# Scheduling of the layer-1 modulation chain among the hooks of the odd layer's q/k/v projections

A Trainium2 kernel in Tile, reviewed for correctness before it was run.

## The reference

~~~python
import jax, jax.numpy as jnp
from jax import lax
import numpy as np
D_MODEL = 1024
BATCH = 1
SEQ = 1024
DEPTH = 2
GRID_W = 64
CTX_LEN = 256
N_FOURIER_GROUPS = 4
FOURIER_GROUP_DIM = D_MODEL // 8
FOURIER_WIDTH = N_FOURIER_GROUPS * FOURIER_GROUP_DIM
N_SGU_HEADS = 4
SGU_HEAD_DIM = D_MODEL // 8
SGU_WIDTH = N_SGU_HEADS * SGU_HEAD_DIM
CHUNK = 128
EVEN_IN_WIDTH = FOURIER_WIDTH + 2 * SGU_WIDTH
EVEN_OUT_WIDTH = FOURIER_WIDTH + SGU_WIDTH
NA_HEADS = 16
NA_HEAD_DIM = D_MODEL // NA_HEADS
WIN_H = 8
WIN_W = 16
D_FF = 2816
CONV_W = 3
N_MOD = 6
EPS = 1e-6
NEG_INF = -1e30
N_EVEN = (DEPTH + 1) // 2
N_ODD = DEPTH // 2
kernel_name = "hybrid_fourier_sgu_natten_dit"
def rms_norm(x, g=None):
    xf = x.astype(jnp.float32)
    y = xf * lax.rsqrt(jnp.mean(xf * xf, axis=-1, keepdims=True) + EPS)
    if g is not None:
        y = y * g.astype(jnp.float32)
    return y.astype(x.dtype)
def modulate(x, g, shift, scale):
    return rms_norm(x, g) * (1 + scale) + shift
def fourier_mix(f):
    y = jnp.fft.fftn(f.astype(jnp.float32), axes=(1, 3), norm="ortho").real
    return y.astype(f.dtype)
def chunk_sgu(u, v, w_s, b_s):
    B_, L, G, C = v.shape
    vc = rms_norm(v).reshape(B_, L // CHUNK, CHUNK, G, C)
    s = jnp.einsum('gpq,bnqgc->bnpgc', w_s, vc) + b_s.T[None, None, :, :, None]
    return u * s.reshape(B_, L, G, C)
def even_mixer(h, w_in, w_s, b_s, w_out):
    B_, L, _ = h.shape
    p = h @ w_in
    f = p[..., :FOURIER_WIDTH].reshape(B_, L, N_FOURIER_GROUPS, FOURIER_GROUP_DIM)
    uv = jax.nn.gelu(p[..., FOURIER_WIDTH:])
    u = uv[..., :SGU_WIDTH].reshape(B_, L, N_SGU_HEADS, SGU_HEAD_DIM)
    v = uv[..., SGU_WIDTH:].reshape(B_, L, N_SGU_HEADS, SGU_HEAD_DIM)
    a = fourier_mix(f).reshape(B_, L, FOURIER_WIDTH)
    b = chunk_sgu(u, v, w_s, b_s).reshape(B_, L, SGU_WIDTH)
    return jnp.concatenate([a, b], axis=-1) @ w_out
def _heads(t):
    B_, L, _ = t.shape
    return t.reshape(B_, L, NA_HEADS, NA_HEAD_DIM).transpose(0, 2, 1, 3)
def _merge(o):
    B_, H, L, d = o.shape
    return o.transpose(0, 2, 1, 3).reshape(B_, L, H * d)
def qkv_heads(h, w_qkv, q_g, k_g):
    q, k, v = jnp.split(h @ w_qkv, 3, axis=-1)
    return rms_norm(_heads(q), q_g), rms_norm(_heads(k), k_g), _heads(v)
def neighbourhood_attention(q, k, v, k_c, v_c, rpb):
    B_, H, L, d = q.shape
    rows = L // GRID_W
    kh = min(WIN_H, rows)
    r = jnp.arange(rows)
    row_start = jnp.clip(r - kh // 2, 0, rows - kh)
    row_idx = row_start[:, None] + jnp.arange(kh)[None, :]
    col = jnp.arange(GRID_W)
    col_start = jnp.clip(col - WIN_W // 2, 0, GRID_W - WIN_W)
    col_mask = (col[None, :] >= col_start[:, None]) & (col[None, :] < col_start[:, None] + WIN_W)
    dr = row_idx - r[:, None] + (WIN_H - 1)
    dc = jnp.clip(col[None, :] - col[:, None] + (WIN_W - 1), 0, 2 * WIN_W - 2)
    bias = rpb[:, dr][:, :, :, dc].transpose(0, 1, 3, 2, 4)
    scale = d ** -0.5
    qg = q.reshape(B_, H, rows, GRID_W, d)
    kg = k.reshape(B_, H, rows, GRID_W, d)[:, :, row_idx]
    vg = v.reshape(B_, H, rows, GRID_W, d)[:, :, row_idx]
    s_loc = jnp.einsum('bhrqd,bhrikd->bhrqik', qg, kg).astype(jnp.float32) * scale + bias
    s_loc = jnp.where(col_mask[:, None, :], s_loc, NEG_INF)
    s_ctx = jnp.einsum('bhrqd,bhcd->bhrqc', qg, k_c).astype(jnp.float32) * scale
    n_loc = kh * GRID_W
    s = jnp.concatenate([s_loc.reshape(B_, H, rows, GRID_W, n_loc), s_ctx], axis=-1)
    p = jax.nn.softmax(s, axis=-1).astype(v.dtype)
    p_loc = p[..., :n_loc].reshape(B_, H, rows, GRID_W, kh, GRID_W)
    p_ctx = p[..., n_loc:]
    o = jnp.einsum('bhrqik,bhrikd->bhrqd', p_loc, vg) + jnp.einsum('bhrqc,bhcd->bhrqd', p_ctx, v_c)
    return o.reshape(B_, H, L, d)
def context_attention(q_c, k_c, v_c):
    s = jnp.einsum('bhqd,bhkd->bhqk', q_c, k_c).astype(jnp.float32) * (q_c.shape[-1] ** -0.5)
    p = jax.nn.softmax(s, axis=-1).astype(v_c.dtype)
    return jnp.einsum('bhqk,bhkd->bhqd', p, v_c)
def conv_ffn(h, w_up, conv_w, conv_b, w_down):
    L = h.shape[1]
    a = h @ w_up
    gate, val = a[..., :D_FF], a[..., D_FF:]
    gp = jnp.pad(gate, ((0, 0), (CONV_W // 2, CONV_W // 2), (0, 0)))
    g = gp[:, 0:L] * conv_w[0] + gp[:, 1:1 + L] * conv_w[1] + gp[:, 2:2 + L] * conv_w[2] + conv_b
    return (jax.nn.silu(g) * val) @ w_down
def setup_inputs(seed: int = 0) -> dict:
    key = jax.random.key(seed)
    ks = jax.random.split(key, 24)
    nrm = jax.random.normal
    D = D_MODEL
    return {
        "x": nrm(ks[0], (BATCH, SEQ, D), jnp.float32),
        "c": nrm(ks[1], (BATCH, D), jnp.float32),
        "ctx": nrm(ks[2], (BATCH, CTX_LEN, D), jnp.float32),
        "c_ctx": nrm(ks[3], (D,), jnp.float32),
        "norm1_g": 1.0 + 0.1 * nrm(ks[4], (DEPTH, D), jnp.float32),
        "norm2_g": 1.0 + 0.1 * nrm(ks[5], (DEPTH, D), jnp.float32),
        "ada_w": 0.5 * D ** -0.5 * nrm(ks[6], (DEPTH, D, N_MOD * D), jnp.float32),
        "ada_b": 0.02 * nrm(ks[7], (DEPTH, N_MOD * D), jnp.float32),
        "even_w_in": D ** -0.5 * nrm(ks[8], (N_EVEN, D, EVEN_IN_WIDTH), jnp.float32),
        "even_w_s": CHUNK ** -0.5 * nrm(ks[9], (N_EVEN, N_SGU_HEADS, CHUNK, CHUNK), jnp.float32),
        "even_b_s": 1.0 + 0.1 * nrm(ks[10], (N_EVEN, N_SGU_HEADS, CHUNK), jnp.float32),
        "even_w_out": EVEN_OUT_WIDTH ** -0.5 * nrm(ks[11], (N_EVEN, EVEN_OUT_WIDTH, D), jnp.float32),
        "odd_w_qkv": D ** -0.5 * nrm(ks[12], (N_ODD, D, 3 * D), jnp.float32),
        "odd_q_g": 1.0 + 0.1 * nrm(ks[13], (N_ODD, NA_HEAD_DIM), jnp.float32),
        "odd_k_g": 1.0 + 0.1 * nrm(ks[14], (N_ODD, NA_HEAD_DIM), jnp.float32),
        "odd_rpb": 0.1 * nrm(ks[15], (N_ODD, NA_HEADS, 2 * WIN_H - 1, 2 * WIN_W - 1), jnp.float32),
        "odd_w_o": D ** -0.5 * nrm(ks[16], (N_ODD, D, D), jnp.float32),
        "ffn_w_up": D ** -0.5 * nrm(ks[17], (DEPTH, D, 2 * D_FF), jnp.float32),
        "ffn_conv_w": CONV_W ** -0.5 * nrm(ks[18], (DEPTH, CONV_W, D_FF), jnp.float32),
        "ffn_conv_b": 0.02 * nrm(ks[19], (DEPTH, D_FF), jnp.float32),
        "ffn_w_down": D_FF ** -0.5 * nrm(ks[20], (DEPTH, D_FF, D), jnp.float32),
    }
def reference(x, c, ctx, c_ctx, norm1_g, norm2_g, ada_w, ada_b, even_w_in, even_w_s, even_b_s, even_w_out,
              odd_w_qkv, odd_q_g, odd_k_g, odd_rpb, odd_w_o, ffn_w_up, ffn_conv_w, ffn_conv_b, ffn_w_down):
    s_lat = jax.nn.silu(c)
    s_ctx = jax.nn.silu(c_ctx)
    for layer in range(DEPTH):
        last = layer == DEPTH - 1
        i = layer // 2
        mod = (s_lat @ ada_w[layer] + ada_b[layer])[:, None, :]
        mod_c = s_ctx @ ada_w[layer] + ada_b[layer]
        sh1, sc1, g1, sh2, sc2, g2 = jnp.split(mod, N_MOD, axis=-1)
        csh1, csc1, cg1, csh2, csc2, cg2 = jnp.split(mod_c, N_MOD, axis=-1)
        h = modulate(x, norm1_g[layer], sh1, sc1)
        h_c = modulate(ctx, norm1_g[layer], csh1, csc1)
        if layer % 2 == 0:
            y = even_mixer(h, even_w_in[i], even_w_s[i], even_b_s[i], even_w_out[i])
            if not last:
                y_c = even_mixer(h_c, even_w_in[i], even_w_s[i], even_b_s[i], even_w_out[i])
        else:
            q, k, v = qkv_heads(h, odd_w_qkv[i], odd_q_g[i], odd_k_g[i])
            q_c, k_c, v_c = qkv_heads(h_c, odd_w_qkv[i], odd_q_g[i], odd_k_g[i])
            y = _merge(neighbourhood_attention(q, k, v, k_c, v_c, odd_rpb[i])) @ odd_w_o[i]
            if not last:
                y_c = _merge(context_attention(q_c, k_c, v_c)) @ odd_w_o[i]
        x = x + g1 * y
        x = x + g2 * conv_ffn(modulate(x, norm2_g[layer], sh2, sc2),
                              ffn_w_up[layer], ffn_conv_w[layer], ffn_conv_b[layer], ffn_w_down[layer])
        if not last:
            ctx = ctx + cg1 * y_c
            ctx = ctx + cg2 * conv_ffn(modulate(ctx, norm2_g[layer], csh2, csc2),
                                       ffn_w_up[layer], ffn_conv_w[layer], ffn_conv_b[layer], ffn_w_down[layer])
    return x
_drawn_inputs = setup_inputs
def setup_inputs(seed=0):
    import zlib
    import numpy as np
    out = dict(_drawn_inputs(seed))
    spreads = {}
    factors = {'ctx': 2.769,
     'even_b_s': 3.456,
     'odd_q_g': 8.0,
     'odd_k_g': 8.0,
     'odd_rpb': 29.066,
     'ffn_conv_b': 8.0}
    for name, (base, spread) in spreads.items():
        noise = np.random.default_rng([zlib.crc32(name.encode()), seed]).standard_normal(out[name].shape)
        drawn = base * np.exp(spread * noise) if base else spread * noise
        out[name] = __import__('jax').numpy.asarray(drawn.astype(out[name].dtype))
    for name, factor in factors.items():
        out[name] = (out[name] * factor).astype(out[name].dtype)
    return out
~~~

## The kernel before

This version passed the check below.

Parts that the change does not touch are left out, as marked.

~~~python
import math
from contextlib import ExitStack
import concourse.bass as bass
import concourse.tile as tile
from concourse import mybir
from concourse.masks import make_identity
from concourse._compat import with_exitstack
F32 = mybir.dt.float32
F32R = mybir.dt.float32r
AF = mybir.ActivationFunctionType
ALU = mybir.AluOpType
PSUM = bass.MemoryType.PSUM
P = 128
D = 1024
KD = D // P
NL = 1024
NCX = 256
NMOD = 6
DFF = 2816
NF = DFF // P
HEADS = 16
HD = 64
NPAIR = HEADS // 2
EPS = 1e-6
GRID_W = 64
ROWS = 16
CB = 8
PASSES = ((0, 0), (0, 1), (1, 0))
# ... lines 29 to 33 left out
HALVES = ((Half(256, 256, [(0, 0, 512, 0)], [(0, 0, 512, 0)], [(0, 0, 510, 0)], (508,)),
# ... lines 35 to 39 left out
WIDTH = (4 * 258, 4 * 324)
# ... lines 41 to 54 left out
class Ffn:
    OPS = ("B00", "B10", "B11", "T1", "T2", "T3", "N4")
    PROD = dict(P1=("A00", "B00"), P2=("A01", "B10"), P3=("S4", "B11"), P4=("A11", "N4"), P5=("S1", "T1"),
                P6=("S2", "T2"), P7=("S3", "T3"))
    ORDER = ("P1", "P2", "P6", "P5", "P7", "P4", "P3")
    FEED = dict(P2=("A00",), P6=("A01",), P5=("S2",), P7=("S1", "load0"), P4=("S3", "A11", "load1"), P3=("S4", "s"))
# ... lines 61 to 63 left out
    BESIDE = {1: (1, 3, 6), 2: (1, 2, 4, 5, 6), 3: (1, 2, 4, 5, 6)}
    POOL = ("A00", "A01", "A11")
    AFTER = dict(P5=1, P4=1, P3=2)
    AFTER2 = dict(P4=1, P3=3)
    STEADY = ("P1", "X2-", "prep", "P2", "c00", "silu-", "mul-", "hA00", "P6", "acth-", "c00+", "actl-", "P5", "U", "hA01",
              "lA00", "X3-", "P7", "hS1", "lS1", "D0", "V", "c11+", "lA01", "P4", "hS2", "hS3", "X0", "lS2", "D1", "c10",
              "lS3", "load0", "hA11", "P3", "lA11", "load1", "X1", "D2", "hS4", "c01+", "gate", "lS4", "taps", "D3", "s")
    FIRST, LAST = 4, NF - 2
# ... lines 72 to 170 left out
    def up_weights(self, f, slots):
# ... lines 172 to 197 left out
        for x in ("A00", "S2", "S1", "S4", "A01", "S3", "A11"):
            steps.update({"h" + x: lambda x=x: high(x), "l" + x: lambda x=x: low(x), x: lambda x=x: (high(x), low(x))})
        steps.update(load0=lambda: load(0), load1=lambda: load(1), s=rows)
        return steps
    def fetch(self, j):
# ... lines 203 to 214 left out
    def up(self, s, f, hooks, downs, prep, beside):
# ... lines 216 to 230 left out
        if g0 + 2 < 2 * NF:
            self.soon = self.up_weights((f + 2) % NF, self.slots)
            steps.update((x, self.soon[x]) for x in ("load0", "load1", "s"))
        gv = net.t(net.hpool, [P, net.width], "hx", bufs=2)
        C0, C1 = gv[:, :2 * n], gv[:, self.w2:self.w2 + 2 * n]
# ... lines 236 to 366 left out
    def run(self, hooks, beside, early, done):
# ... lines 368 to 375 left out
        for s, norm in ((0, self.ahead()), (1, beside)):
            if s == 1:
                next(beside, None)
            ups = []
            for f in range(NF):
# ... lines 381 to 385 left out
                ups.append(self.up(s, f, hooks,
                                   [lambda later, d=d, j=f - 2: self.down(s, j, j % 2 * 4 + d, None, later) for d in range(4)]
                                   if 2 <= f < NF - 1 else [], lambda f=f: prep(f),
                                   {i: lambda: next(norm, None) for i in self.BESIDE.get(f, ())}))
                hooks = {}
                if f < 2 and s == 0:
                    next(ups[f])
                if f or s:
                    for one in ups:
# ... lines 395 to 398 left out
            for d in range(4, KD):
                self.down(s, NF - 3, d)
                next(side, None)
            prep(NF)
            for b, block in enumerate(self.blocks(s) if s else [None]):
                for d in range(KD):
# ... lines 405 to 410 left out
                    elif d % 3 == 0:
                        next(side, None)
            for _ in side:
                pass
class Net:
# ... lines 416 to 421 left out
    def t(self, pool, shape, tag, dtype=F32, bufs=None):
# ... lines 423 to 425 left out
        return pool.tile(shape, dtype, tag=tag, name=self.nm(tag), **kw)
# ... lines 427 to 627 left out
    def spread_to(self, out, col):
        for i in range(0, col.shape[1], 4):
            n = min(4, col.shape[1] - i)
            pm = self.spread(col[:, i:i + n], n)
            self.nc.scalar.activation(out[:, i * P:i * P + pm.shape[1]], pm, AF.Copy)
    def finish(self, mats, srcs, order, update, ffn, acc, square):
        queue, cols, left = [], {}, []
        self.roots(acc(0)[0][:, 0:1])
        seq = (0, 2, 1) if len(srcs) == 3 else (0, 1)
        for b in seq:
            for e, w, outs in mats:
                self.proj([(w, [outs[b]])], [srcs[b]], order, hooks=queue.pop(0) if queue else None)
                with self.tc.high_priority():
                    update(e, b, outs[b])
                    square(e, b)
            def sums(b=b):
# ... lines 644 to 646 left out
            def rest(b=b):
# ... lines 648 to 650 left out
                if b == seq[-2]:
                    left.append(ffn.operands(0))
                    for _ in range(4):
                        next(left[0])
            if b == seq[-1]:
                for _ in left[0]:
# ... lines 657 to 677 left out
    def blocks(self, xl, xc, h):
        res = []
        for st, x, lo, n, c, ho in ((0, xl, 0, 512, 0, self.lat), (0, xl, 512, 512, 512, self.lat + 512),
                                    (1, xc, 0, NCX, NL, 0)):
            if x is not None:
                res.append((slice(c, c + n), st, [t[:, lo:lo + n] for t in x],
                            h and [[p[:, ho:ho + n] for p in hk] for hk in h]))
        return res
    def operand(self, i):
        tag, bufs = ("hs", 14) if i < 7 else ("hx", 2)
# ... lines 688 to 695 left out
    def even(self, h, ada, spill, ws, hooks, close):
        nc, a, tc = self.nc, self.a, self.tc
        w_in = a["even_w_in"][0]
        G = 4
        srcs = self.srcs(h, True)
        def go(*cols, ws=None, hooks=None, fill=0):
            hooks = hooks or {}
            def hook(i):
                for _ in range(fill // KD + (i < fill % KD)):
                    next(ada, None)
                if i in hooks:
                    hooks[i]()
            items, res = [], []
            for i, col in enumerate(cols):
                pl = self.t(self.ps, [P, NL], "ps")
                pc = self.t(self.ps, [P, 512], "pq")
                items.append((ws[i] if ws else self.weights(w_in[:, col * P:(col + 1) * P]),
                              [pl[:, 0:512], pl[:, 512:1024], pc[:, 0:NCX]]))
                res.append((pl, pc[:, 0:NCX]))
            self.proj(items, srcs, by_block=len(cols) > 1, apart=True,
                      hooks={i: lambda i=i: hook(i) for i in range(KD)})
            return res
        ss = self.t(self.cpool, [P, G, 10], "ss")
        v = []
# ... lines 720 to 724 left out
        with tc.tile_pool(name="sgu", bufs=1) as pool:
# ... lines 726 to 781 left out
                    o = sl[:, i * P:(i + 1) * P] if i < 8 else sc[:, (i - 8) * P:(i - 7) * P]
                    self.mm3(o, [vs[g][:, q, i * P:(i + 1) * P] for q in range(2)], [ws[g][:, q, :] for q in range(2)])
                for x, o, nt in ((sl, b[g][0], 8), (sc[:, 0:NCX], b[g][1], 2)):
                    nc.vector.tensor_tensor(o.rearrange("p (n c) -> p n c", c=P), x.rearrange("p (n c) -> p n c", c=P),
                                            bs[:, g, :].unsqueeze(1).broadcast_to([P, nt, P]), ALU.add)
            def norms():
                nc.scalar.activation(rv, ss, AF.Sqrt, bias=self.eps, scale=1.0 / P)
                nc.vector.reciprocal(rv, rv)
                gate(0)
            for g in range(G):
                next(bias)
                hk = {5: lambda g=g: mix(g)}
                if g == 0:
                    hk[1] = lambda: (spatial(), norms())
                pl, pc = go(4 + g, hooks=hk, fill=6)[0]
                if g + 1 < G:
                    gate(g + 1)
                u = self.t(pool, [P, NL + NCX], "ut", bufs=2)
                nc.scalar.activation(u[:, 0:NL], pl, AF.Gelu_apprx_tanh)
                nc.scalar.activation(u[:, NL:], pc, AF.Gelu_apprx_tanh)
                nc.vector.tensor_tensor(b[g][0], b[g][0], u[:, 0:NL], ALU.mult)
                nc.vector.tensor_tensor(b[g][1], b[g][1], u[:, NL:], ALU.mult)
            for _ in ada:
                pass
        ws = [self.weights(w_in[:, g * P:(g + 1) * P]) for g in range(2)]
        close()
        fstack = ExitStack()
        pool = fstack.enter_context(tc.tile_pool(name="four", bufs=1))
        tabs = self.tables(pool)
        f, work = [], None
        for g in range(G):
            hk = {3: lambda w=work: next(w), 7: lambda w=work: next(w)} if work else {}
            pl, pc = go(g, ws=ws[g:g + 1], hooks=hk)[0]
            if g + 2 < G:
                ws.append(self.weights(w_in[:, (g + 2) * P:(g + 3) * P]))
            fl, fc = self.xl(), self.xc()
            nc.scalar.activation(fl, pl, AF.Copy)
            nc.vector.tensor_copy(fc, pc)
            f.append((fl, fc))
            work = self.fourier(fl, fc, tabs, pool)
            next(work)
        def steps():
            next(work)
            yield
            next(work)
            fstack.close()
            yield
        return f, b, steps()
    def tables(self, pool):
        nc, a = self.nc, self.a
        def load(name, n, k):
            x = self.t(pool, [P, 2, k, n], name, F32R)
            nc.gpsimd.dma_start(x, a[name].rearrange("q (k p) n -> p q k n", p=P))
            return [[x[:, q, i] for q in range(2)] for i in range(k)]
        cst, = load("dftc", 256, 1)
        xt = load("dftx", 256, 1)
        altr = self.t(pool, [1, 512], "altr", F32R)
        altc = self.t(pool, [P, 4], "altc", F32R)
        nc.gpsimd.dma_start(altr, a["altr"])
        nc.gpsimd.dma_start(altc, a["altc"])
        return cst, load("dftl", NL, 4), xt, altr, altc
    def fourier(self, fl, fc, tables, pool):
        nc = self.nc
        cst, tabs, xt, altr, altc = tables
        pl = self.t(self.ps, [P, 2, 512], "ps")
        pc = self.t(self.ps, [P, 512], "pq")[:, 0:NCX].rearrange("p (i n) -> p i n", i=2)
        pm = self.t(self.ps, [P, 512], "pq")
        streams = [(fl, NL, pl, tabs, altr, altc[:, 0:2], pm[:, 0:P], pm[:, 256:258]),
                   (fc, NCX, pc, xt, altr[:, 0:P], altc[:, 2:4], pm[:, P:2 * P], pm[:, 258:260])]
        def parts(half):
            return self.t(pool, [P, 2, half], f"fo{half}", F32R, bufs=3)
        def split2(dst, src):
            nc.scalar.activation(dst[:, 0], src, AF.Copy)
            nc.vector.tensor_tensor(dst[:, 1], src, f32(dst[:, 0]), ALU.subtract)
        eo, em = [], []
        for f, L, ps, *_ in streams:
            half = L // 2
            rev = f[:, L - 1:half:-1]
            nc.vector.tensor_copy(ps[:, 0, 0:1], f[:, 0:1])
            nc.vector.tensor_tensor(ps[:, 0, 1:half], f[:, 1:half], rev, ALU.add)
            nc.vector.memset(ps[:, 1, 0:1], 0.0)
            nc.vector.tensor_tensor(ps[:, 1, 1:half], f[:, 1:half], rev, ALU.subtract)
            eo.append([parts(half) for _ in range(2)])
            for i in range(2):
                split2(eo[-1][i], ps[:, i])
            em.append(self.t(pool, [P, 2, 2], "em", F32R, bufs=4))
            self.split(em[-1][:, 0, :], em[-1][:, 1, :], f[:, half:half + 2])
        yield
        sts, mss = [], []
        for (f, L, ps, tb, ar, ac, mid, _), es, e in zip(streams, eo, em):
            half = L // 2
            self.mm3(mid[0:2], [e[:, i, :] for i in range(2)], [cst[i][:, 0:P] for i in range(2)])
            ms = self.t(pool, [2, 2, P], "ms", F32R, bufs=2)
            up = float(NL // L) ** 0.5
            nc.scalar.activation(ms[:, 0, :], mid[0:2], AF.Copy, scale=up)
            nc.vector.scalar_tensor_tensor(ms[:, 1, :], mid[0:2], up, f32(ms[:, 0, :]), ALU.mult, ALU.subtract)
            mss.append(ms)
            sts.append([])
            for i in range(2):
                for lt in range(half // P):
                    self.mm3(ps[:, i, lt * P:(lt + 1) * P], [es[i][:, q, lt * P:(lt + 1) * P] for q in range(2)],
                             [cst[q][:, i * P:(i + 1) * P] for q in range(2)])
            for i in range(2):
                sts[-1].append(parts(half))
                split2(sts[-1][i], ps[:, i])
        yield
        for (f, L, ps, tb, ar, ac, _, end), st, ms in zip(streams, sts, mss):
            half = L // 2
            nt = half // P
            for i in range(2):
                for lt in range(nt):
                    self.mm3(ps[:, i], [st[i][:, q, lt * P:(lt + 1) * P] for q in range(2)],
                             [tb[lt][q][:, i * half:(i + 1) * half] for q in range(2)],
                             first=(lt == 0), last=(lt == nt - 1 and i == 1))
                if i == 0:
                    for q in range(2):
                        nc.tensor.matmul(ps[:, 0], ms[0:1, q, :], ar, start=False, stop=(q == 1))
            for lt in range(nt):
                for q in range(2):
                    nc.tensor.matmul(end, st[0][:, q, lt * P:(lt + 1) * P], ac,
                                     start=(lt == 0 and q == 0), stop=False)
            for q in range(2):
                nc.tensor.matmul(end, ms[0:1, q, :], ar[:, 0:2], start=False, stop=(q == 1))
            sn = self.t(pool, [P, 512], "sn", bufs=1)[:, :half]
            nc.scalar.activation(sn, ps[:, 1], AF.Copy)
            nc.vector.tensor_tensor(f[:, 0:half], ps[:, 0], sn, ALU.subtract)
            nc.vector.tensor_tensor(f[:, L - 1:half:-1], ps[:, 0, 1:half], sn[:, 1:half], ALU.add)
            nc.scalar.activation(f[:, half:half + 1], end[:, 0:1], AF.Copy)
        yield
    def headnorm(self, pk, n, g, pool):
        nc = self.nc
        sp = self.t(pool, [P, 2, n], f"hsp{n}", F32R, bufs=1)
        r = self.t(pool, [P, n], f"hsq{n}", bufs=2 if n == 512 else 1)
        nc.scalar.activation(sp[:, 0], pk, AF.Square)
        nc.scalar.activation(r, pk, AF.Square)
        nc.gpsimd.tensor_tensor(sp[:, 1], r, f32(sp[:, 0]), ALU.subtract)
        def rest():
            pm = self.t(self.ps, [P, 512], "pq")[:, :n]
            for q in range(2):
                nc.tensor.matmul(pm, self.blk, sp[:, q], start=(q == 0), stop=(q == 1))
            nc.scalar.activation(r, pm, AF.Sqrt, bias=self.eps)
            nc.vector.reciprocal(r, r)
            nc.vector.scalar_tensor_tensor(r, pk, g, r, ALU.mult, ALU.mult)
            return r
        return rest
    def cols(self, ap):
        return ap.rearrange("p (r cb c) -> p cb r c", cb=CB, c=8)
    def percol(self, ap, lo):
        r0 = lo // GRID_W
        return ap.rearrange("p (cb r c) -> p cb r c", cb=CB, c=8)[:, :, r0:r0 + 8, :]
    def qkv_begin(self, h, which):
        pl = [self.t(self.ps, [P, 512], "pq") for _ in range(2)]
        w = self.weights(self.a["odd_w_qkv"][0][:, which * D:which * D + P])
        self.proj([(w, [pl[0][:, 0:508]])], [lambda k, p: h[k][p][:, NCX:NCX + 508]])
        return w, pl
    def qkv(self, h, pool, ready, begun):
        nc, a = self.nc, self.a
        w = a["odd_w_qkv"][0]
        def qk(pr, which, pl, pc):
            g = self.qg if which == 0 else self.kg
            o = self.t(pool, [P, 2, NL + NCX], "kvs", F32R, bufs=2)
            def latents(lo, norm):
                kn = norm()
                nc.scalar.activation(self.percol(o[:, 0, 0:NL], lo), self.cols(kn), AF.Copy)
                nc.vector.tensor_tensor(self.percol(o[:, 1, 0:NL], lo), self.cols(kn),
                                        self.percol(f32(o[:, 0, 0:NL]), lo), ALU.subtract)
                if lo == 512 and which == 0:
                    nc.sync.dma_start(self.qd[pr].rearrange("s p n -> p s n"), f32(o[:, :, 0:NL]))
            def context(norm):
                kn = norm()
                self.split(o[:, 0, NL:], o[:, 1, NL:], kn)
                nc.sync.dma_start(self.kd[pr].rearrange("s p n -> p s n"), f32(o))
            res = [lambda lo=lo, n=self.headnorm(pl[lo // 512], 512, g, pool): latents(lo, n) for lo in (0, 512)]
            if which == 1:
                res.append(lambda n=self.headnorm(pc, NCX, g, pool): context(n))
            return res
        def vv(pr, pl, pc):
            vt = self.t(pool, [P, NL + NCX], "vt", bufs=1)
            for lo in (0, 512):
                nc.scalar.activation(self.percol(vt[:, 0:NL], lo), self.cols(pl[lo // 512]), AF.Copy)
            nc.vector.tensor_copy(vt[:, NL:], pc)
            def rest():
                o = self.t(pool, [P, 2 * (NL + NCX)], "kvs", F32R, bufs=2)
                ts = [self.t(self.ps, [P, 512], tag) for tag in ("pq", "pq", "pq")]
                for i in range(10):
                    nc.tensor.transpose(ts[i // 4][:, i % 4 * P:(i % 4 + 1) * P], vt[:, i * P:(i + 1) * P], self.ident)
                for x, i0, nt in ((ts[0], 0, 4), (ts[1], 4, 4), (ts[2][:, 0:NCX], 8, 2)):
                    src = x.rearrange("p (i e c) -> p e i c", i=nt, e=2)
                    dst = [o.rearrange("p (e i q c) -> p e i q c", e=2, i=10, q=2)[:, :, i0:i0 + nt, q]
                           for q in range(2)]
                    nc.scalar.activation(dst[0], src, AF.Copy)
                    nc.vector.tensor_tensor(dst[1], src, f32(dst[0]), ALU.subtract)
                nc.sync.dma_start(self.vd[2 * pr:2 * pr + 2].rearrange("e p n -> p e n"),
                                  f32(o).rearrange("p (e n) -> p e n", e=2))
            return [rest]
        more = self.ada_chain([(1, j, (0,)) for j in (2, 3, 4, 5)], lambda what, n: self.t(pool, [P, n], "adx" + what, bufs=2 if what == "w" else 1), 256, 1)
        def hooks():
            res = {i: f for i, f in zip((1, 3, 5) if len(todo) > 1 else (2,), todo[:3])}
            if len(todo) > 3:
                res[7] = lambda rest=todo[3:]: [f() for f in rest]
            res.update({i: lambda: next(more, None) for i in (0, 6)})
            return res
        todo = []
        for pr in range(NPAIR):
            items, outs = [], []
            pc = None
            for which in range(3):
                early = pr == 0 and which < 2
                if early:
                    wt, pl = begun[which]
                else:
                    pl = [self.t(self.ps, [P, 512], "pq") for _ in range(2)]
                    wt = self.weights(w[:, which * D + pr * P:which * D + (pr + 1) * P])
                apart = pr == 0 and which == 2
                pc = self.t(self.ps, [P, 512], "pq")[:, 0:NCX] if which and not apart else None
                o = pl + ([pc] if pc is not None else [])
                if early:
                    o = [pl[0][:, 508:512]] + o[1:]
                items.append((wt, o))
                outs.append((which, pl, pc))
                if pr == 0 and which == 0:
                    continue
                srcs = self.srcs(h, True)
                if early:
                    srcs[0] = lambda k, p: h[k][p][:, NCX + 508:NCX + 512]
                self.proj(items, srcs, by_block=early, hooks=hooks())
                if apart:
                    pc = self.t(self.ps, [P, 512], "pq")[:, 0:NCX]
                    self.proj([(wt, [pc])], srcs[2:])
                    outs = [(which, pl, pc)]
                todo = []
                for wh, pl, px in outs:
                    todo += qk(pr, wh, pl, px) if wh < 2 else vv(pr, pl, px)
                items, outs = [], []
            ready(pr)
        for f in todo:
            f()
        for _ in more:
            pass
    def bias_setup(self, pool):
        nc, a = self.nc, self.a
        r = self.t(pool, [HEADS, 15, 31], "rpb", bufs=1)
        nc.sync.dma_start(r, a["odd_rpb"][0])
        for c0 in range(0, 8, 2):
            e = self.t(pool, [HEADS, 2, 31, 24], "rpe", bufs=1)
            nc.gpsimd.memset(e, 0.0)
            for c in range(2):
                nc.gpsimd.tensor_scalar(e[:, c, 8:23, :], r[:, :, 7 - c0 - c:31 - c0 - c], -1.0, None, ALU.mult)
            for rq in range(ROWS):
                nc.gpsimd.dma_start(self.bd[:, rq, c0:c0 + 2],
                                  e[:, :, 15 - rq:31 - rq, :].rearrange("h c r x -> h c (r x)"))
            yield
    def att_begin(self, pool):
        nc, a = self.nc, self.a
        self.att0, self.att1 = pool, None
        self.bias = {}
        self.mi = self.t(pool, [P, 384], "maski")
        self.mr = self.t(pool, [P, P], "maskr")
        nc.sync.dma_start(self.mi, a["maski"])
        nc.sync.dma_start(self.mr, a["maskr"])
    def att_load(self, hd):
        nc = self.nc
        pr, e = hd // 2, hd % 2
        pool = (self.att0, self.att1)[e]
        sl = slice(e * HD, (e + 1) * HD)
        if hd < 2:
            self.bias[e] = self.t(pool, [P, 896 + 512], f"bias{e}")
            for lo in (384, 1152):
                nc.gpsimd.memset(self.bias[e][:, lo:lo + 256], 0.0)
        raw = self.t(self.att0, [P, ROWS, 3, 8], "braw")
        nc.sync.dma_start(raw.rearrange("p r k c -> p (r k c)"), self.bd[hd].rearrange("r c x -> (r c) x"))
        k = self.t(pool, [P, NL + NCX], f"k{e}", F32R)
        q = self.t(pool, [P, NL], f"q{e}", F32R)
        ql = self.t(pool, [P, NL], f"ql{e}", F32R)
        v = self.t(pool, [P, 10, 2, HD], f"v{e}", F32R)
        for i in range(2):
            nc.sync.dma_start(f32(k[i * HD:(i + 1) * HD]), self.kd[pr, i, sl])
            nc.sync.dma_start(f32(q[i * HD:(i + 1) * HD]), self.qd[pr, 0, sl])
            nc.sync.dma_start(f32(ql[i * HD:(i + 1) * HD]), self.qd[pr, 1, sl])
        nc.sync.dma_start(f32(v).rearrange("p i s c -> p (i s c)"), self.vd[hd])
        b = self.bias[e]
        rk = raw.rearrange("p r k c -> p k r c")
        mi = self.mi.rearrange("p (k r c) -> p k r c", k=3, c=8)
        mr = self.mr.rearrange("p (r c) -> p r c", c=8).unsqueeze(1).broadcast_to([P, 2, ROWS, 8])
        for lo, n, k0, m in ((896, 2, 1, mr), (0, 3, 0, mi), (640, 2, 0, mr)):
            nc.gpsimd.tensor_tensor(b[:, lo:lo + n * P].rearrange("p (k r c) -> p k r c", k=n, c=8),
                                    rk[:, k0:k0 + n], m, ALU.add)
        return q, ql, k, v, b
    def attention(self, pool, first, xl):
        nc = self.nc
        self.att1 = pool
        tiles, st, ph, sums = {0: first}, {}, {}, {}
        oo, of, todo, wide, scaled, done, first_scores = [], [], [], [], [], [], []
        def keys(cb):
            loc = list(range(max(cb - 1, 0), min(cb + 2, CB)))
            return [8, 9] + loc if cb == CB - 1 else loc + [8, 9]
        def slots(cb):
            u = cb % 2
            ks = [cb + 1, cb - 1, cb] if u else [cb - 1, cb, cb + 1]
            return [k for k in ks if 0 <= k < CB] + [8, 9]
        def scores(hd, cb):
            if cb == 2 and hd + 1 < HEADS:
                tiles[hd + 1] = self.att_load(hd + 1)
            q, ql, k, v, b = tiles[hd]
            ks = keys(cb)
            s = self.t(self.ps, [P, NL], "st")
            c = slice(cb * P, (cb + 1) * P)
            if cb == CB - 1:
                runs = [(0, 8, 2), (256, cb - 1, 2)]
            else:
                n = len(ks) - 2
                runs = [(512 - n * P, ks[0], n), (512, 8, 2)]
            for lo, kt, n in runs:
                o = s[:, lo:lo + n * P]
                kc = slice(kt * P, (kt + n) * P)
                nc.tensor.matmul(o, q[:, c], k[:, kc], start=True, stop=False)
                nc.tensor.matmul(o, ql[:, c], k[:, kc], start=False, stop=True)
            st[hd, cb] = s[:, runs[0][0]:runs[1][0] + runs[1][2] * P], b
            if cb % 2 == 0:
                first_scores[:] = [s]
        def biasmax(hd, cb):
            s, b = st[hd, cb]
            bo = 896 if cb == 0 else 384 if cb == CB - 1 else 0
            n = s.shape[1]
            t = self.t(pool, [P, 640], "t", bufs=4)
            m = self.t(pool, [P, 1], "m", bufs=4)
            nc.vector.tensor_tensor_reduce(out=t[:, :n], in0=s, in1=b[:, bo:bo + n], scale=1.0, scalar=3.0e38,
                                           op0=ALU.add, op1=ALU.min, accum_out=m)
            st[hd, cb] = t[:, :n], m
        def expo(hd, cb):
            t, m = st[hd, cb]
            pr, e = hd // 2, hd % 2
            if e == 0 and cb == 0 and pr > 0:
                sums[pr] = self.t(pool, [P, CB, 2], "sums", bufs=2)
            nc.scalar.activation(t, t, AF.Exp, bias=m, scale=-1.0, accum_out=sums[pr][:, cb, e:e + 1])
        def flip(hd, cb):
            t, _ = st[hd, cb]
            j, u = cb // 2, cb % 2
            if u == 0:
                ph[hd, j] = self.t(pool, [P, 2, 5, 2, P], "ph", F32R, bufs=2), self.t(self.ps, [P, 512], "tx")
            tl, tx = self.t(self.ps, [P, 512], "tl"), ph[hd, j][1]
            for i, kt in enumerate(slots(cb)):
                src = t[:, keys(cb).index(kt) * P:(keys(cb).index(kt) + 1) * P]
                o = tl[:, i * P:(i + 1) * P] if kt < 8 else tx[:, (2 * (kt - 8) + u) * P:(2 * (kt - 8) + u + 1) * P]
                nc.tensor.transpose(o, src, self.ident)
            n = len(slots(cb)) - 2
            st[hd, cb] = tl[:, :n * P].rearrange("p (k q) -> p k q", q=P), ph[hd, j][0][:, :, 3 - n:3, u]
        def high(hd, cb):
            tl, v = st[hd, cb]
            nc.scalar.activation(v[:, 0], tl, AF.Copy)
        def low(hd, cb):
            tl, v = st.pop((hd, cb))
            nc.vector.tensor_tensor(v[:, 1], tl, f32(v[:, 0]), ALU.subtract)
        def xparts(hd, j):
            p, tx = ph[hd, j]
            return [p[:, q, 3:5].rearrange("p k u q -> p (k u q)") for q in range(2)], tx
        def highx(hd, j):
            v, tx = xparts(hd, j)
            nc.scalar.activation(v[0], tx, AF.Copy)
        def lowx(hd, j):
            v, tx = xparts(hd, j)
            nc.vector.tensor_tensor(v[1], tx, f32(v[0]), ALU.subtract)
        def values(hd, j):
            p = ph.pop((hd, j))[0]
            v = tiles[hd][3]
            po = self.t(self.ps, [P, 512], "po")[:, 0:256]
            both = [(8, 3), (9, 4), (2 * j, 1), (2 * j + 1, 2)]
            one = [(kt, u) for u, kt in ((0, 2 * j - 1), (1, 2 * j + 2)) if 0 <= kt < CB]
            for n, (kt, i) in enumerate(both[:3]):
                nc.tensor.matmul(po, v[:, kt], p[:, 0, i], start=(n == 0), stop=False)
            for kt, u in one:
                o = po[:, u * P:(u + 1) * P]
                nc.tensor.matmul(o, v[:, kt], p[:, 0, 0, u], start=False, stop=False)
                nc.tensor.matmul(o[0:HD], v[:, kt, 0], p[:, 1, 0, u], start=False, stop=False)
            for kt, i in both:
                nc.tensor.matmul(po[0:HD], v[:, kt, 0], p[:, 1, i], start=False, stop=False)
            nc.tensor.matmul(po, v[:, both[3][0]], p[:, 0, both[3][1]], start=False, stop=True)
            st[hd, j, "o"] = po
        def upper(hd, j):
            po = st[hd, j, "o"]
            lo = self.t(pool, [P, 256], "low", bufs=1)
            nc.scalar.activation(lo[HD:P], po[HD:P], AF.Copy)
            st[hd, j, "o"] = po, lo
        def four(ap):
            return ap.rearrange("p (u r c) -> p u r c", u=2, c=8)
        def chunk(t, j):
            return t.rearrange("p (r cb c) -> p cb r c", cb=CB, c=8)[:, 2 * j:2 * j + 2]
        def add(hd, j):
            po, lo = st.pop((hd, j, "o"))
            pr, e = hd // 2, hd % 2
            if e == 0 and j == 0:
                oo.append(self.operand(pr))
                of.append(self.t(self.wpool, [P, NL], "wr", bufs=2))
            nc.vector.tensor_tensor(chunk(of[pr], j)[e * HD:(e + 1) * HD], four(po[0:HD]), four(lo[HD:P]), ALU.add)
            if e == 1:
                rc = self.t(pool, [P, 2, 2], "rc", bufs=4)
                nc.vector.reciprocal(rc, sums[pr][:, 2 * j:2 * j + 2])
                todo.append((pr, j, rc))
        def widen():
            pr, j, rc = todo.pop(0)
            rb = self.t(pool, [P, 2, P], "rb", bufs=1)
# ... lines 1183 to 1266 left out
    def run(self, out):
# ... lines 1268 to 1275 left out
        T = NL + NCX
        pool = tc.tile_pool
# ... lines 1278 to 1293 left out
        with pool(name="psa", bufs=2, space=PSUM) as self.ps:
# ... lines 1295 to 1334 left out
            for k in range(KD):
                next(first)
                turn(0, k)
            rms(0)
# ... lines 1339 to 1379 left out
            fstack = ExitStack()
            hooks = {1: lambda: next(work), 4: lambda: (next(work), operand(3, f[3]))}
            for d in range(KD):
                x1, x2 = self.xl(), self.xc()
# ... lines 1384 to 1393 left out
                blks = self.blocks(xl, xc, None)
                def update(e, i, out):
                    c, st, xs, _ = blks[i]
                    nc.vector.scalar_tensor_tensor(xs[e], out, self.mod[:, 0, st, 2, e:e + 1], xs[e],
                                                   ALU.mult, ALU.add)
                if d == KD - 1:
                    for _ in more:
                        pass
                    astack.close()
                    ffn.first_weights()
                    ffn.begin()
                    hooks = self.finish(items, self.srcs(y, True), order, update, ffn, sq.get,
                                        lambda e, i: sq.add(e, i, blks[i][2][e]))
                    break
                self.proj([it[1:] for it in items], self.srcs(y, True), order=order, hooks=hooks)
                if d == 0:
                    fp = fstack.enter_context(pool(name="ffn0", bufs=1))
                    more = self.ada_chain([(1, 1, (0, 1)), (1, 0, (0, 1))], lambda what, n: (
                        self.t(fp, [P, D], "wq", bufs=3) if what == "acc" else self.t(fp, [P, D], "wd", bufs=4))[:, :n], wait=1)
                    hooks = {i: lambda: next(more, None) for i in (0, 2, 4, 6)}
                    ffn = Ffn(self, 0, (xl, xc), [t for k in order[:7] for t in y[k]], fp)
                    sq = ffn.sq
                for e, w, outs in items:
                    for i in range(3):
                        update(e, i, outs[i])
                        sq.add(e, i, blks[i][2][e])
                items = []
# ... lines 1421 to 1492 left out
        with pool(name="psd", bufs=2, space=PSUM, reuse_waits="tile") as self.ps, pool(name="ffn1", bufs=1) as fp:
            ffn = Ffn(self, 1, (xl,), [t for k in range(KD - 1) for t in o[k]], fp)
            sq = ffn.sq
            blks = self.blocks(xl, None, None)
            def update(e, i, out):
                xs = blks[i][2]
                nc.vector.scalar_tensor_tensor(xs[e], out, self.mod[:, 1, 0, 2, e:e + 1], xs[e], ALU.mult, ALU.add)
# ... lines 1500 to 1502 left out
            for d in range(1, KD):
# ... lines 1504 to 1509 left out
                if d == KD - 1:
                    ffn.begin()
                    hooks = self.finish(items, self.srcs(o, False), range(KD), update, ffn, sq.get,
                                        lambda e, i: sq.add(e, i, blks[i][2][e]))
                    break
                self.proj([items[0][1:]], self.srcs(o, False))
                for i in range(2):
                    update(d, i, outs[i])
                    sq.add(d, i, blks[i][2][d])
                items = []
# ... lines 1520 to 1578 left out
_INS = ['x', 'c', 'ctx', 'c_ctx', 'norm1_g', 'norm2_g', 'ada_w', 'ada_b', 'even_w_in', 'even_w_s', 'even_b_s',
        'even_w_out', 'odd_w_qkv', 'odd_q_g', 'odd_k_g', 'odd_rpb', 'odd_w_o', 'ffn_w_up', 'ffn_conv_w',
        'ffn_conv_b', 'ffn_w_down']
_OUTS = [((1, 1024, 1024), 'float32')]
def kernel(**inputs):
# ... lines 1584 to 1590 left out
    for name, a in [(n, _np.ascontiguousarray(inputs[n])) for n in _INS] + list(_constants().items()):
        arrays[f"in_{name}_dram"] = a
        args[name] = nc.dram_tensor(f"in_{name}_dram", a.shape, _mybir.dt.from_np(a.dtype), kind="ExternalInput").ap()
    outs = []
    for i, (shape, dtype) in enumerate(_OUTS):
        dt = _mybir.dt.from_np(_np.dtype(dtype))
        outs.append(nc.dram_tensor(f"out_{i}_dram", shape, dt, kind="ExternalOutput").ap())
# ... lines 1598 to 1602 left out
~~~

## The change

The odd layer's q, k and v projections run pair by pair, and each projection carries callbacks at its eight contraction steps. These callbacks finish the previous projection (head norms, the splitting into two parts, the v transposes, the stores to DRAM) and advance the generator `more`, which computes the layer-1 modulation vectors. The change advances that generator four times per projection instead of two. The modulation work then ends earlier and fills more of the gaps between matmuls, leaving less for the drain after the loop.

~~~diff
--- before.py
+++ after.py
@@ -978,9 +978,9 @@
         def hooks():
             res = {i: f for i, f in zip((1, 3, 5) if len(todo) > 1 else (2,), todo[:3])}
             if len(todo) > 3:
                 res[7] = lambda rest=todo[3:]: [f() for f in rest]
-            res.update({i: lambda: next(more, None) for i in (0, 6)})
+            res.update({i: lambda: next(more, None) for i in (0, 2, 4, 6)})
             return res
         todo = []
         for pr in range(NPAIR):
             items, outs = [], []
~~~

## The check

The check is the build for the chip, then a run in the instruction-level simulator with its race detector on. The run must end, and the outputs must be finite and agree with the reference within bounds. The ways it can end:

A. it passes
B. a data race: two accesses to the same memory (SBUF, PSUM or DRAM) that nothing orders, a PSUM bank conflict among them
C. a semaphore race: a wait that different increments can meet, or an increment or clear that is not ordered with a wait and can change what the wait sees
D. deadlock or hang: instructions wait on each other for ever, whether the build finds the cycle, the simulator stops, or the run times out
E. NaN or inf turns up in an output or on the way
F. wrong values: finite, but they differ from the reference by more than the check allows
G. a read of memory that was never written or still holds another tile's data, or an access out of bounds
H. the build refuses the kernel: no space, an operand or instruction that the hardware rules do not allow, or a check of the builder such as low-precision accumulation
I. the chip stops the program with an error

## The review, before the run

**The hook dictionary (least trusted).** `hooks()` first places the deferred work: `res = {i: f for i, f in zip((1, 3, 5) if len(todo) > 1 else (2,), todo[:3])}`. It then runs `res.update({i: lambda: next(more, None) for i in (0, 2, 4, 6)})`. With several entries, the deferred work sits at 1, 3, 5 and 7, and the new keys do not collide. With exactly one entry it sits at key 2. `dict.update` replaces key 2, so that function is no longer referenced by the hooks. With the old keys (0, 6) nothing collided.

**When `todo` has length one.**
- Pair 0, q: `continue`, so there is no projection.
- Pair 0, k (with q): `todo` is empty. Afterwards it holds 2 + 3 = 5 entries.
- Pair 0, v: five entries go to keys 1, 3, 5 and 7, which is safe. Afterwards `todo = [rest]`, because `vv` returns `[rest]`.
- Pair 1, q: one entry at key 2, which is overwritten. `todo = []` follows the projection, so `rest` is lost.
- Pair 1, k: the two q entries go to 1 and 3, which is safe.
- Pair 1, v: three entries go to 1, 3 and 5, which is safe. This leaves `[rest]` again.

The loss repeats at the q projection of pairs 1 to 7, so the v work of pairs 0 to 6 never runs. Only pair 7's `rest` survives, through the final `for f in todo: f()`.

**What the lost function wrote.** `rest` transposes `vt`, splits it, and issues the only visible store to `vd`: `nc.sync.dma_start(self.vd[2 * pr:2 * pr + 2]...)`. Therefore `vd[0]` to `vd[13]` have no writer and only heads 14 and 15 are stored. `att_load` reads every head: `nc.sync.dma_start(f32(v)..., self.vd[hd])`. Head 0's load takes 128 × 1280 fp32 values that nothing wrote. `values` then uses them as the stationary operand in `nc.tensor.matmul(po, v[:, kt], ...)`. If the load is not refused, NaN reaches `po`, `of` and the residual.

**Ordering.** No write to `vd[0..13]` exists, so there is nothing for those loads to race with. `qd` and `kd` are still stored by `latents` and `context`, all of which keep their keys.

**Slots.** `vt` has `bufs=1`. Without `rest` it is written and never read, so it is released after its writers. `kvs` loses one allocation per pair, and `pq` loses three transpose tiles per pair. Pressure falls, so a slot cycle from the removed work is unlikely.

**The chain itself.** `next(more, None)` is harmless once the generator is exhausted, and `for _ in more` still drains it. The `adx` tiles have two slots for `w` and one otherwise. The chain's order is unchanged and only its position moves. The layer-0 tail already advances a similar chain at (0, 2, 4, 6). The body of `ada_chain` is not shown, so a small deadlock chance remains.

**Shapes, dtypes, numerics.** The change touches no operand or instruction, and the surviving work keeps its layouts.

**Which report comes first.** The first wrong event is the load of never-written DRAM for head 0. The simulator fills such memory with NaN, so the same fault could be reported as NaN at the load or at the first value matmul. If scratch DRAM held finite data instead, the result would be wrong values. A build refusal is possible.

A 3%, B 2%, C 1%, D 4%, E 36%, F 6%, G 44%, H 3%, I 1%.

Forecast: G.

## The result

The version produced NaN or inf.

~~~text
NonfiniteError: vd_59 has 163840 nan elements, 100%
~~~

## The repair

A later version passed the same check. Against the failing version:

~~~diff
--- before.py
+++ after.py
@@ -973,19 +973,19 @@
                     nc.vector.tensor_tensor(dst[1], src, f32(dst[0]), ALU.subtract)
                 nc.sync.dma_start(self.vd[2 * pr:2 * pr + 2].rearrange("e p n -> p e n"),
                                   f32(o).rearrange("p (e n) -> p e n", e=2))
             return [rest]
         more = self.ada_chain([(1, j, (0,)) for j in (2, 3, 4, 5)], lambda what, n: self.t(pool, [P, n], "adx" + what, bufs=2 if what == "w" else 1), 256, 1)
         def hooks():
             res = {i: f for i, f in zip((1, 3, 5) if len(todo) > 1 else (2,), todo[:3])}
             if len(todo) > 3:
                 res[7] = lambda rest=todo[3:]: [f() for f in rest]
-            res.update({i: lambda: next(more, None) for i in (0, 2, 4, 6)})
+            res.update({i: lambda: next(more, None) for i in ((0, 3, 4, 6) if 2 in res else (0, 2, 4, 6))})
             return res
         todo = []
         for pr in range(NPAIR):
             items, outs = [], []
             pc = None
             for which in range(3):
                 early = pr == 0 and which < 2
                 if early:
                     wt, pl = begun[which]
~~~

## Why

The fault is a key collision in the dictionary that `hooks()` builds. Deferred work is placed first: `res = {i: f for i, f in zip((1, 3, 5) if len(todo) > 1 else (2,), todo[:3])}`. A list of exactly one entry therefore lands on key 2. The changed line, `res.update({i: lambda: next(more, None) for i in (0, 2, 4, 6)})`, also writes key 2, and `update` replaces what is there. The deferred function is no longer in the dictionary. After the projection `todo = []` drops the last other reference, so it never runs. No instruction is emitted for it and nothing complains at that point.

The list has one entry in one recurring situation. `vv` ends with `return [rest]`, so after each v projection `todo` holds one function, and the next projection is q of the following pair. In pair 0, q is skipped by `continue`, k starts with an empty list, and v starts with 2 + 3 = 5 entries at keys 1, 3, 5 and 7. For pairs 1 to 7, q starts with one entry, k with two and v with three. So the seven `rest` functions of pairs 0 to 6 are lost. Pair 7's is called by `for f in todo: f()` after the loop.

Each `rest` holds the only store to `vd` in the printed code: `nc.sync.dma_start(self.vd[2 * pr:2 * pr + 2].rearrange("e p n -> p e n"), ...)`. Heads 0 to 13 of `vd` are therefore never written. `att_load` reads each head with `nc.sync.dma_start(f32(v).rearrange("p i s c -> p (i s c)"), self.vd[hd])`. Its destination is `[P, 10, 2, HD]`, which is 128 × 10 × 2 × 64 = 163840 elements, the count in "vd_59 has 163840 nan elements, 100%". The simulator fills memory that was never written with NaN, so one whole head reads as NaN. The message names `vd` itself, so the values were caught in the DRAM source, before any matmul used them.

The repair changes one line: the chain's keys become `(0, 3, 4, 6) if 2 in res else (0, 2, 4, 6)`. The test looks at `res` before the update. When the single entry holds key 2, the chain uses key 3, which is free in that case, and still advances four times. When `todo` is empty, or has two or more entries, key 2 is free and the even keys stand. All seven `rest` functions run again, so all 16 heads are stored. This cures the fault and does not merely silence the check. The other lines in that hunk are context.

Moving the lone entry to a free odd key and leaving the chain at `(0, 2, 4, 6)` should serve equally; not run.

The message does not name the head. `attention` starts with `tiles` as `{0: first}` and `scores` loads head `hd + 1`, which points to head 0, but the call that makes `first` is left out. Nor is the declaration of `vd` shown, so 163840 as one head rests on the load's shape.

## On a chip

Yes. The code would issue no store of v for heads 0 to 13, so attention would use whatever the DRAM buffer already held and give wrong results, and nothing in the printed code would stop the program. This rests on the code; what the buffer would hold, and whether it would be finite, is not shown.

## The review in hindsight

The review named the cause exactly but chose another letter, G, with E at 36%. The deciding step was to count the entries of `todo` before each projection, find the list of one at "Pair 1, q: one entry at key 2, which is overwritten", and follow the lost `rest` to the only store to `vd`. Its count of "128 × 1280 fp32 values" equals the 163840 in the message.

The step that went wrong is the choice under "Which report comes first". The review assumed that a load from never-written DRAM would be reported as a read of unwritten memory. Yet its next sentence says that the simulator fills such memory with NaN and that the fault could be reported as NaN at the load. With that filling, unwritten bytes look like values, and a check on the values reports them as nonfinite. Nothing printed about `vd` points to bytes that still belong to an earlier tile.

One smaller claim is too firm. The lost allocations occur for seven pairs, not for every pair, since pair 7's `rest` still runs.

## What to carry to other kernels

When callbacks are merged into a dictionary by step number, list the keys taken for every possible length of the pending list, the length of one included, because `update` drops a callback without a word. A dropped callback takes its stores with it, so look for the buffer whose only writer was inside it and for the loads that still read it. Here a load from DRAM that was never written showed up as NaN under the buffer's name; when the count equals one whole slice of a buffer, check first whether the store of that slice is missing.
